# A change to a kernel

A Trainium2 kernel in Tile for eight cores. Each change is traced through the code before it is run; then its result is given, and at the end why.

## The inputs

From the reference program:

~~~python
D_MODEL = 1024
BATCH = 1
SEQ = 256
DEPTH = 2
DEC_BATCH = 1
DEC_SEQ = 2048
PAST_LEN = 512
GRID_W = 64
N_MIXERS = 2
N_CONV_LAYERS = (DEPTH + 1) // 2
N_NA_LAYERS = DEPTH // 2
CONV_WIDTH = D_MODEL
CONV_K = 31
N_HEADS = 16
HEAD_DIM = D_MODEL // N_HEADS
NA_WIDTH = N_HEADS * HEAD_DIM
NA_ROW_WIN = 8
NA_COL_WIN = 16
Q_BLOCK = 128
EPS = 1e-6
NEG_INF = -1e30
kernel_name = 'hybrid_conv_natten_prefix_dit_step'
_drawn_inputs = setup_float32
def setup_float32(seed: int = 0) -> dict:
    key = jax.random.key(0)
    ks = jax.random.split(key, 20)
    f32 = jnp.float32
    nrm = lambda k, shape, s: jax.random.normal(k, shape, f32) * s
    return {
        'x_prompt': nrm(ks[0], (BATCH, SEQ, D_MODEL), 1.0),
        'x_sample': nrm(ks[1], (DEC_BATCH, DEC_SEQ, D_MODEL), 1.0),
        'c': nrm(ks[2], (DEC_BATCH, D_MODEL), 1.0),
        'cache_k': nrm(ks[3], (DEC_BATCH, N_NA_LAYERS, PAST_LEN, N_HEADS, HEAD_DIM), 1.0),
        'cache_v': nrm(ks[4], (DEC_BATCH, N_NA_LAYERS, PAST_LEN, N_HEADS, HEAD_DIM), 1.0),
        'c_ctx': nrm(ks[5], (D_MODEL,), 1.0),
        'norm_g': 1.0 + nrm(ks[6], (DEPTH, D_MODEL), 0.02),
        'ada_w': nrm(ks[7], (DEPTH, D_MODEL, 3 * D_MODEL), 0.5 * D_MODEL ** -0.5),
        'ada_b': nrm(ks[8], (DEPTH, 3 * D_MODEL), 0.02),
        'conv_w_in': nrm(ks[9], (N_CONV_LAYERS, D_MODEL, 3 * CONV_WIDTH), D_MODEL ** -0.5),
        'conv_dw_w': nrm(ks[10], (N_CONV_LAYERS, CONV_K, CONV_WIDTH), CONV_K ** -0.5),
        'conv_dw_b': nrm(ks[11], (N_CONV_LAYERS, CONV_WIDTH), 0.02),
        'conv_ln_g': 1.0 + nrm(ks[12], (N_CONV_LAYERS, CONV_WIDTH), 0.02),
        'conv_ln_b': nrm(ks[13], (N_CONV_LAYERS, CONV_WIDTH), 0.02),
        'conv_w_out': nrm(ks[14], (N_CONV_LAYERS, CONV_WIDTH, D_MODEL), CONV_WIDTH ** -0.5),
        'na_w_in': nrm(ks[15], (N_NA_LAYERS, D_MODEL, 4 * NA_WIDTH), D_MODEL ** -0.5),
        'na_rpb': nrm(ks[16], (N_NA_LAYERS, N_HEADS, 2 * NA_ROW_WIN - 1, 2 * NA_COL_WIN - 1), 0.1),
        'na_w_out': nrm(ks[17], (N_NA_LAYERS, NA_WIDTH, D_MODEL), NA_WIDTH ** -0.5),
        'final_g': 1.0 + nrm(ks[18], (D_MODEL,), 0.02),
    }
def setup_float32(seed=0):
    import zlib
    import numpy as np
    out = dict(_drawn_inputs(seed))
    spreads = {}
    factors = {'cache_k': 5.229,
     'cache_v': 4.376,
     'norm_g': 2.965,
     'conv_dw_b': 8.0,
     'conv_ln_g': 8.0,
     'conv_ln_b': 8.0,
     'na_rpb': 64.0,
     'final_g': 8.202}
    for name, (base, spread) in spreads.items():
        noise = np.random.default_rng([zlib.crc32(name.encode()), seed]).standard_normal(out[name].shape)
        drawn = base * np.exp(spread * noise) if base else spread * noise
        out[name] = __import__('jax').numpy.asarray(drawn.astype(out[name].dtype))
    for name, factor in factors.items():
        out[name] = (out[name] * factor).astype(out[name].dtype)
    return out
def setup_inputs():
    return {k: jnp.asarray(v).astype(jnp.bfloat16) for k, v in setup_float32(0).items()}
~~~

## The kernel

This version passes the check below. Parts that the changes do not touch are left out, as marked.

~~~python
import ml_dtypes
import numpy as np
import concourse.bass as bass
from concourse import mybir
from concourse.libnrt import PhysicalAddress, logical_to_physical_core_id
from concourse.kernels.custom_comms.operand import get_peer_info
BF = mybir.dt.bfloat16
F32 = mybir.dt.float32
I32 = mybir.dt.int32
AF = mybir.ActivationFunctionType
OP = mybir.AluOpType
AX = mybir.AxisListType
CORES = ("core_a", "core_b", "hbm")
GROUPS = [list(range(8))]
EPS = 1e-6
XW = 352
CW = 320
TW = 288
ND = [12] * 7 + [6]
RT = [(0, 11), (4, 15), (12, 15), (20, 12)]
RTYPE = [0, 1, 1, 2]
TY_ROW = [(4, 11), (0, 15), (0, 12)]
COL0 = [0, 8, 24, 32]
TY_COL = [16, 8, 0]
CTYPE = [0, 1, 1, 2]
TYOFF = {}
# ... lines 27 to 31 left out
BTOT = _o
def input_shard_spec():
    return {
        "cache_k": (None, None, None, CORES, None),
        "cache_v": (None, None, None, CORES, None),
        "na_rpb": (None, CORES, None, None),
        "ada_w": (None, None, CORES),
        "ada_b": (None, CORES),
    }
def _mask_table():
# ... lines 42 to 44 left out
    for a in range(3):
        rt = reps_r[a]
        k0 = RT[rt][0]
        for b in range(3):
            nr = RT[rt][1]
            j = reps_c[b]
            nr = (nr + 3) // 4 * 4
            blk = np.full((8, 16, nr, 32), -1e30, np.float32)
            for qr in range(8):
                r = rt * 8 + qr
# ... lines 55 to 61 left out
            o = TYOFF[(a, b)]
            m[:, o:o + nr * 32] = blk.reshape(128, nr * 32)
    return m
def kernel(tc, ins, outs):
    nc = tc.nc
    V, S, T, G, SY = nc.vector, nc.scalar, nc.tensor, nc.gpsimd, nc.sync
    pid = nc.partition_id()
    ident_d = nc.inline_tensor(np.eye(128, dtype=ml_dtypes.bfloat16), name="c_ident")
    identf_d = nc.inline_tensor(np.eye(48, dtype=np.float32), name="c_identf")
    mask_d = nc.inline_tensor(_mask_table().astype(ml_dtypes.bfloat16), name="c_mask")
    edge = np.ones((8, 128, 2), np.float32)
    edge[0, :, 0] = 0
# ... lines 74 to 77 left out
    with st_all:
        P = st_all.enter_context(tc.tile_pool(name="persist", bufs=1))
        pss = ExitStack()
        PSX = [pss.enter_context(tc.tile_pool(name="ps", bufs=8, space=bass.MemoryType.PSUM, reuse_waits="tile"))]
        def ps(shape, dt=F32, name="ps"):
            return PSX[0].tile(shape, dt, name=name, tag="ps")
        x1T = P.tile([128, 8, TW], F32, name="x1T")
        AD = [P.tile([128, 2, 24], F32, name=f"AD{l}") for l in range(2)]
        GS = [P.tile([128, 2, 8], F32, name=f"GS{l}") for l in range(2)]
        vecs = P.tile([128, 48], F32, name="vecs")
        wnq = P.tile([128, 8, 4, 128], BF, name="wnq")
        h1 = [P.tile([128, 8, w], BF, name=f"h1{i}") for i, w in enumerate((128, 160))]
        OWN = [(0, 128), (128, 288)]
        ident = P.tile([128, 128], BF, name="ident")
        identf = P.tile([48, 48], F32, name="identf")
        ones = P.tile([128, 128], BF, name="ones")
        kcl = P.tile([128, 4, 128], BF, name="kcl")
        vc = P.tile([128, 4, 2, 65], BF, name="vc")
        edget = P.tile([128, 2], F32, name="edget")
        epst = P.tile([128, 1], F32, name="epst")
        warm2 = P.tile([128, 1], F32, name="warm2")
        l0s = ExitStack()
        L0 = l0s.enter_context(tc.tile_pool(name="l0", bufs=1))
        es = ExitStack()
        E = es.enter_context(tc.tile_pool(name="early", bufs=1))
        PE, DVE, ACT, SP = (mybir.EngineType.PE, mybir.EngineType.DVE, mybir.EngineType.Activation, mybir.EngineType.SP)
# ... lines 104 to 109 left out
        warm = E.tile([128, 1], F32, name="warm")
        cst = E.tile([16, 128], BF, name="cst")
        rowW = E.tile([124, 2, 128], BF, name="rowW")
        rowA = E.tile([48, 128], BF, name="rowA")
        adab = E.tile([2, 2, 384], BF, name="adab")
        xa = E.tile([128, 3, 1024], BF, name="xa")
        xn0 = E.tile([128, 3, 1024], BF, name="xn0")
        ssq = E.tile([128, 3], F32, name="ssq")
        csl = E.tile([16, 128], BF, name="csl")
        cT = E.tile([128, 2, 8], BF, name="cT")
        ag48 = [E.tile([48, 128], F32, name=f"ag48{l}") for l in range(2)]
        wdw = L0.tile([128, 248], F32, name="wdw")
        wdwb = L0.tile([128, 248], BF, name="wdwb")
        xT = L0.tile([128, 8, XW], BF, name="xT")
        xh = L0.tile([128, 8, XW], BF, name="xh")
        dg = [L0.tile([128, 31 - ND[m], 128], BF, name=f"dg{m}") for m in range(8)]
        adaw, agat = [], []
        def load_adaw(l):
            adaw.append(E.tile([128, 8, 384], BF, name="adaw", tag="adaw", bufs=1))
            SY.dma_start(out=adaw[l][:], in_=ins["ada_w"][l, :, :].rearrange("(k p) n -> p k n", p=128))
        def ada_rows(l):
            pa = ps([2, 384], name="pa")
            for k in range(8):
                T.matmul(pa[:], lhsT=cT[:, :, k], rhs=adaw[l][:, k, :], start=(k == 0), stop=(k == 7))
            return pa
        def ada_send(l, pa):
            arow = E.tile([2, 384], F32, name="arow", tag="arow", bufs=1)
            agat.append(E.tile([2, 8, 384], F32, name="agat", tag="agat", bufs=1))
            V.tensor_tensor(out=arow[:], in0=pa[:], in1=adab[:, l, :], op=OP.add)
            with tc.collective(replica_groups=GROUPS, shared_outs=[agat[l][:]], sems=1) as cc:
                inc = cc.remote_dma_broadcast_einops(agat[l][:], arow[:], remote_sem=cc.sems[0], repeat="R p f -> S p R f")
                cc.wait_inc(cc.sems[0], inc, acquire=[agat[l][:]])
        def ada_recv(l):
            for s in range(2):
                SY.dma_start(out=ag48[l][s * 24:(s + 1) * 24, :],
                             in_=agat[l][s:s + 1, :, :].rearrange("s r (m c) -> s (r m) c", c=128))
        def ada_params(l):
            pp = ps([128, 48], name="pp")
            T.matmul(pp[:], lhsT=ag48[l][:], rhs=identf[:], start=True, stop=True)
            V.tensor_copy(out=AD[l][:].rearrange("p a b -> p (a b)"), in_=pp[:])
            for s in range(2):
                V.scalar_tensor_tensor(out=GS[l][:, s, :], in0=AD[l][:, s, 8:16], scalar=1.0,
                                       in1=vecs[:, l * 8:(l + 1) * 8], op0=OP.add, op1=OP.mult)
        def diag_v(m, i0, i1):
            t0 = ND[m]
            wsl = wdwb[:, :].rearrange("p (t k) -> p t k", k=8)[:, t0 + i0:t0 + i1, m]
            V.tensor_tensor(out=dg[m][:, i0:i1, :], in0=ident[:].unsqueeze(1).to_broadcast([128, i1 - i0, 128]),
                            in1=wsl.unsqueeze(2).to_broadcast([128, i1 - i0, 128]), op=OP.mult)
        def diag_s(m, i0, i1):
            for i in range(i0, i1):
                t = ND[m] + i
                S.activation(out=dg[m][:, i, :], in_=ident[:], func=AF.Copy, scale=wdw[:, t * 8 + m:t * 8 + m + 1])
        def xpose(src, t):
            w = 128 if t < 2 else 96
            px = ps([128, 8, 128], BF, name="px")
            for k in range(8):
                T.transpose(px[:, k, 0:w], src[0:w, t, k * 128:(k + 1) * 128], ident[0:w, 0:w])
            return px
        with tc.manual_schedule(engines={PE, DVE, ACT, SP}):
            SY.dma_start(out=cst[0:8, :], in_=ins["c"].rearrange("o (k p) -> (o k) p", p=128))
            S.dma_start(out=cst[8:16, :], in_=ins["c_ctx"].rearrange("(k p) -> k p", p=128))
            S.dma_start(out=ident[:], in_=ident_d[:, :])
# ... lines 172 to 176 left out
            G.memset(xa[96:128, 2, :], 0.0)
            SY.dma_start(out=xa[:, 0:2, :], in_=xs[0, bass.ds(pid * 256, 256), :].rearrange("(t p) d -> p t d", p=128))
            SY.dma_start(out=xa[0:16, 2, :], in_=xs[0, bass.ds(pl * 256 + 240, 16), :])
            S.dma_start(out=xa[16:32, 2, :], in_=xs[0, bass.ds(pr * 256, 16), :])
            SY.dma_start(out=xa[32:48, 2, :], in_=xp[0, bass.ds(pl * 32 + 16, 16), :])
            S.dma_start(out=xa[48:80, 2, :], in_=xp[0, bass.ds(pid * 32, 32), :])
            SY.dma_start(out=xa[80:96, 2, :], in_=xp[0, bass.ds(pr * 32, 16), :])
            G.dma_start(out=rowA[0:16, :], in_=ins["norm_g"].rearrange("l (k p) -> (l k) p", p=128))
            for i, nm in enumerate(["conv_dw_b", "conv_ln_g", "conv_ln_b"]):
# ... lines 186 to 188 left out
            wa = L0.tile([128, 8, 1024], BF, name="wa", tag="w", bufs=3)
            wb = L0.tile([128, 8, 1024], BF, name="wb", tag="w", bufs=3)
            SY.dma_start(out=wb[:, :, 0:512], in_=wsrc[:, :, 1024:1536])
            V.memset(warm[:], 0.0)
            V.memset(ones[:], 1.0 / 1024)
# ... lines 194 to 209 left out
            ada_recv(0)
            SY.dma_start(out=wa[:, :, 0:512], in_=wsrc[:, :, 0:512])
            SY.dma_start(out=wb[:, :, 512:1024], in_=wsrc[:, :, 1536:2048])
            SY.dma_start(out=wa[:, :, 512:1024], in_=wsrc[:, :, 512:1024])
            load_adaw(1)
            wz = L0.tile([128, 8, 1024], BF, name="wz", tag="w", bufs=3)
            SY.dma_start(out=wz[:], in_=wsrc[:, :, 2048:3072])
            SY.dma_start(out=kcl[:], in_=ins["cache_k"][0, 0].rearrange("(a p) h d -> p a (h d)", p=128))
            G.memset(vc[:, :, :, 64:65], 1.0)
            for h in range(2):
                SY.dma_start(out=vc[:, :, h, 0:64], in_=ins["cache_v"][0, 0, :, h, :].rearrange("(a p) d -> p a d", p=128))
            V.tensor_tensor_reduce(out=xn0[:, 1, :], in0=xa[:, 1, :], in1=xa[:, 1, :], scale=1.0, scalar=0.0, op0=OP.mult, op1=OP.add,
                                   accum_out=ssq[:, 1:2])
            for t in (0, 2):
# ... lines 224 to 240 left out
            for k in range(8):
                for s, (a, b) in enumerate([(0, 288), (288, 352)]):
# ... lines 243 to 245 left out
                    else:
                        V.tensor_scalar(out=h0[:, k, a:b], in0=xh[:, k, a:b], scalar1=GS[0][:, s, k:k + 1],
                                        scalar2=AD[0][:, s, k:k + 1], op0=OP.mult, op1=OP.add)
            for a, e in [(0, 0), (272, 1), (288, 0), (336, 1)]:
                V.tensor_scalar_mul(h0[:, :, a:a + 16], h0[:, :, a:a + 16], edget[:, e:e + 1])
# ... lines 251 to 257 left out
        u = L0.tile([128, 8, XW], BF, name="u")
        v = L0.tile([128, 8, CW], BF, name="v")
        zs = L0.tile([128, 8, CW], BF, name="zs")
        vq = L0.tile([128, 8, CW], BF, name="vq")
        pcs, accs = {}, {}
        def ab(m):
            pa_ = ps([128, XW], name="pa_")
            pb_ = ps([128, XW], name="pb_")
            for k in range(8):
                T.matmul(pb_[:], lhsT=wb[:, k, m * 128:(m + 1) * 128], rhs=h0[:, k, :], start=(k == 0), stop=(k == 7))
            for k in range(8):
                T.matmul(pa_[:], lhsT=wa[:, k, m * 128:(m + 1) * 128], rhs=h0[:, k, :], start=(k == 0), stop=(k == 7))
            sg = L0.tile([128, XW], F32, name="sg", tag="sg", bufs=2)
            S.activation(out=sg[:], in_=pb_[:], func=AF.Tanh, scale=0.5)
            V.scalar_tensor_tensor(out=u[:, m, :], in0=sg[:], scalar=1.0, in1=pa_[:], op0=OP.add, op1=OP.mult)
        def conv(m):
            pc = ps([128, CW], name="pc")
            pcs[m] = pc
            for i, t in enumerate(range(ND[m], 31)):
                T.matmul(pc[:], lhsT=dg[m][:, i, :], rhs=u[:, m, 1 + t:1 + t + CW], start=(t == ND[m]), stop=(t == 30))
        def tap(m, t):
            if t == 0:
                accs[m] = L0.tile([128, CW], F32, name="acc", tag="acc", bufs=3)
                V.tensor_scalar(out=accs[m][:], in0=u[:, m, 1:1 + CW], scalar1=wdw[:, m:m + 1], scalar2=vecs[:, 16 + m:17 + m],
                                op0=OP.mult, op1=OP.add)
            else:
                V.scalar_tensor_tensor(out=accs[m][:], in0=u[:, m, 1 + t:1 + t + CW], scalar=wdw[:, t * 8 + m:t * 8 + m + 1],
                                       in1=accs[m][:], op0=OP.mult, op1=OP.add)
        def taps(m):
            for i in range(6):
                if m > 0:
                    tap(m - 1, 6 + i)
                if m < 8:
                    tap(m, i)
        def vfin(m):
            V.tensor_tensor(out=v[:, m, :], in0=pcs[m][:], in1=accs[m][:], op=OP.add)
        def vsq(m):
            S.activation(out=vq[:, m, :], in_=v[:, m, :], func=AF.Square)
        def diag_g(m, i0, i1):
            for i in range(i0, i1):
                t = ND[m] + i
                G.tensor_scalar_mul(dg[m][:, i, :], ident[:], wdw[:, t * 8 + m:t * 8 + m + 1])
        def stats(k):
            T.matmul(pmu[:], lhsT=ones[:], rhs=v[:, k, :], start=(k == 0), stop=(k == 7))
            T.matmul(pms[:], lhsT=ones[:], rhs=vq[:, k, :], start=(k == 0), stop=(k == 7))
        mu = L0.tile([128, CW], F32, name="mu")
        mu2 = rs1 = None
        r1t = L0.tile([128, TW], F32, name="r1t")
        sq1 = vq
        t2 = u
        HALF = [((0, 128), [(0, 0, 128, 0, 16)]),
                ((128, CW), [(0, 0, 128, 128, 144), (1, 160, 192, 256, 304)])]
        pzs, t1s, pos, xns = {}, {}, {}, {}
        def zmm(hf, m0, nm):
            a, b = HALF[hf][0]
            pz = ps([128, nm, b - a], name="pz")
            for i in range(nm):
                for k in range(8):
                    T.matmul(pz[:, i, :], lhsT=wz[:, k, (m0 + i) * 128:(m0 + i + 1) * 128], rhs=h0[:, k, 16 + a:16 + b],
                             start=(k == 0), stop=(k == 7))
            pzs[(hf, m0)] = (pz, nm)
        def zsil(hf, m0):
            a, b = HALF[hf][0]
            pz, nm = pzs.pop((hf, m0))
            S.activation(out=zs[:, m0:m0 + nm, a:b], in_=pz[:], func=AF.Silu)
        def ln_sub(hf, k0):
            a, b = HALF[hf][0]
            t1 = L0.tile([128, 4, b - a], F32, name="t1", tag=f"t1{hf}", bufs=2)
            t1s[(hf, k0)] = t1
            V.tensor_tensor(out=t1[:], in0=v[:, k0:k0 + 4, a:b], in1=mu[:, a:b].unsqueeze(1).to_broadcast([128, 4, b - a]), op=OP.subtract)
        def ln_mul(hf, k0):
            a, b = HALF[hf][0]
            t1 = t1s[(hf, k0)]
            V.tensor_tensor(out=t1[:], in0=t1[:], in1=rs1[:, a:b].unsqueeze(1).to_broadcast([128, 4, b - a]), op=OP.mult)
        def ln_silu(hf, k):
            a, b = HALF[hf][0]
            S.activation(out=t2[:, k, a:b], in_=t1s[(hf, k // 4 * 4)][:, k % 4, :], func=AF.Silu, scale=vecs[:, 24 + k:25 + k],
                         bias=vecs[:, 32 + k:33 + k])
        def zmul(hf, k0):
            a, b = HALF[hf][0]
            V.tensor_tensor(out=zs[:, k0:k0 + 4, a:b], in0=t2[:, k0:k0 + 4, a:b], in1=zs[:, k0:k0 + 4, a:b], op=OP.mult)
        def outproj(hf, m):
            (a, b), segs = HALF[hf]
            po = ps([128, b - a], name="po")
            for k in range(8):
                T.matmul(po[:], lhsT=wo[:, k, m * 128:(m + 1) * 128], rhs=zs[:, k, a:b], start=(k == 0), stop=(k == 7))
            for s, c0, c1, d, x0 in segs:
                V.scalar_tensor_tensor(out=x1T[:, m, d:d + c1 - c0], in0=po[:, c0:c1], scalar=AD[0][:, s, 16 + m:17 + m],
                                       in1=xT[:, m, x0:x0 + c1 - c0], op0=OP.mult, op1=OP.add)
        def sq(hf, m0, nm, eng):
            d0, d1 = OWN[hf]
            xv = x1T[:, m0:m0 + nm, d0:d1]
            if eng is S:
                S.activation(out=sq1[:, m0:m0 + nm, d0:d1], in_=xv, func=AF.Square)
            else:
                eng.tensor_tensor(out=sq1[:, m0:m0 + nm, d0:d1], in0=xv, in1=xv, op=OP.mult)
        def norm_r(hf):
            d0, d1 = OWN[hf]
            pq = ps([128, TW], name="pq")
            for k in range(8):
                T.matmul(pq[:, d0:d1], lhsT=ones[:], rhs=sq1[:, k, d0:d1], start=(k == 0), stop=(k == 7))
            S.activation(out=r1t[:, d0:d1], in_=pq[:, d0:d1], func=AF.Abs_reciprocal_sqrt, bias=epst[:, 0:1])
        def norm_x(hf, k0):
            d0, d1 = OWN[hf]
            xn = xns[(hf, k0)] = u[:, k0:k0 + 4, d0:d1]
            V.tensor_tensor(out=xn, in0=x1T[:, k0:k0 + 4, d0:d1],
                            in1=r1t[:, d0:d1].unsqueeze(1).to_broadcast([128, 4, d1 - d0]), op=OP.mult)
        def norm_h(hf, k):
            d0, d1 = OWN[hf]
            xn = xns[(hf, k // 4 * 4)]
            for s, (a, b) in enumerate([(d0, min(d1, 256)), (256, d1)]):
                if b <= a:
                    continue
                if k % 4 == 3 and s == 0:
                    S.activation(out=h1[hf][:, k, a - d0:b - d0], in_=xn[:, k % 4, a - d0:b - d0], func=AF.Identity,
                                 scale=GS[1][:, s, k:k + 1], bias=AD[1][:, s, k:k + 1])
                else:
                    V.tensor_scalar(out=h1[hf][:, k, a - d0:b - d0], in0=xn[:, k % 4, a - d0:b - d0], scalar1=GS[1][:, s, k:k + 1],
                                    scalar2=AD[1][:, s, k:k + 1], op0=OP.mult, op1=OP.add)
        def gather(i):
            with tc.collective(replica_groups=GROUPS, shared_outs=[H[i][:]], sems=1) as cc:
                inc = cc.remote_dma_broadcast_einops(H[i][:].rearrange("p r k t -> p r (k t)"), h1[i][:].rearrange("p k t -> p (k t)"),
                                                     remote_sem=cc.sems[0], repeat="R p f -> S p R f")
                cc.wait_inc(cc.sems[0], inc, acquire=[H[i][:]])
        with tc.manual_schedule(engines={PE, DVE, ACT}):
            pmu = ps([128, CW], name="pmu")
            pms = ps([128, CW], name="pms")
            for m in range(8):
# ... lines 386 to 405 left out
                if m == 3:
# ... lines 407 to 409 left out
                    R = hrs.enter_context(tc.tile_pool(name="hr", bufs=1, side="right", reuse_waits="tile"))
                    H = [R.tile([128, 8, 8, w], BF, name=f"H{i}") for i, w in enumerate((128, 160))]
                    tb = R.tile([16, 37, 48], BF, name="tb")
                    G.memset(tb[:], 0.0)
                    rsrc = ins["na_rpb"]
                    for q in range(16):
                        SY.dma_start(out=tb[q:q + 1, 4:34, q + 1:q + 32], in_=rsrc.rearrange("o h a c -> o (h a) c"))
                    base = R.tile([128, 2, 720], BF, name="base")
                    for r in range(8):
                        for h in range(2):
                            SY.dma_start(out=base[r * 16:(r + 1) * 16, h, :],
                                         in_=tb[:, 15 * h + 7 - r:15 * h + 22 - r, :].rearrange("q a b -> q (a b)"))
            wo = L0.tile([128, 8, 1024], BF, name="wo", tag="w", bufs=3)
            SY.dma_start(out=wo[:], in_=wosrc)
            nsrc = ins["na_w_in"][0].rearrange("(k p) (g n) -> p k g n", p=128, g=4)
            for g in range(4):
                SY.dma_start(out=wnq[:, :, g, :], in_=nsrc[:, :, g, bass.ds(pid * 128, 128)])
            vsq(6)
            conv(7)
# ... lines 429 to 437 left out
            mu2 = L0.tile([128, XW], F32, name="mu2", tag="sg", bufs=2)
            rs1 = L0.tile([128, XW], F32, name="rs1", tag="sg", bufs=2)
# ... lines 440 to 443 left out
            for a, b in ((0, 128), (128, CW)):
                V.scalar_tensor_tensor(out=mu2[:, a:b], in0=mu2[:, a:b], scalar=-1.0, in1=pms[:, a:b], op0=OP.mult, op1=OP.add)
                S.activation(out=rs1[:, a:b], in_=mu2[:, a:b], func=AF.Abs_reciprocal_sqrt, bias=epst[:, 0:1])
            S.activation(out=warm2[:], in_=rs1[:, 128:129], func=AF.Silu)
            ln_mul(0, 0)
            ln_sub(0, 4)
            ln_mul(0, 4)
            for k0 in (0, 4):
                zsil(0, k0)
                for k in range(k0, k0 + 4):
                    ln_silu(0, k)
            ln_sub(1, 0)
            ln_mul(1, 0)
            zmul(0, 0)
            ln_sub(1, 4)
            zmul(0, 4)
            ln_mul(1, 4)
            for m in range(4):
                outproj(0, m)
            for k in range(8):
                ln_silu(1, k)
            S.activation(out=warm2[:], in_=t2[:, 7, 128:129], func=AF.Abs_reciprocal_sqrt, scale=0.0, bias=epst[:, 0:1])
            sq(0, 0, 4, V)
            for m in range(4, 8):
                outproj(0, m)
            sq(0, 4, 2, S)
            sq(0, 6, 2, V)
            norm_r(0)
            zmm(1, 6, 2)
            S.activation(out=warm2[:], in_=r1t[:, 0:1], func=AF.Silu)
            norm_x(0, 0)
            norm_x(0, 4)
            for k in range(8):
                norm_h(0, k)
            gather(0)
            for m0 in range(0, 8, 2):
                zsil(1, m0)
                if m0 % 4 == 2:
                    zmul(1, m0 - 2)
            for m in range(8):
                outproj(1, m)
                if m % 2:
                    sq(1, m - 1, 2, S)
                if m == 5:
                    S.activation(out=warm2[:], in_=sq1[:, 5, 128:129], func=AF.Abs_reciprocal_sqrt, scale=0.0, bias=epst[:, 0:1])
            norm_r(1)
            norm_x(1, 0)
            for k in range(4):
                norm_h(1, k)
            norm_x(1, 4)
            for k in range(4, 8):
                norm_h(1, k)
            S.activation(out=warm2[:], in_=r1t[:, 128:129], func=AF.Silu)
            gather(1)
        l0s.close()
        pss.close()
        PS = pss.enter_context(tc.tile_pool(name="psa", bufs=2, space=bass.MemoryType.PSUM, reuse_waits="tile"))
        M = st_all.enter_context(tc.tile_pool(name="mid", bufs=1, reuse_waits="tile"))
        PW = (128, 96, 64)
        JP = [(0, 0), (0, 64), (1, 0), (2, 0)]
        GT = [M.tile([128, 8, w], BF, name=f"GT{i}") for i, w in enumerate(PW)]
        GR = [M.tile([128, 8, w], BF, name=f"GR{i}") for i, w in enumerate(PW)]
        x1k = [M.tile([128, 1024], BF, name=f"x1k{i}") for i in range(3)]
        GBS = M.tile([128, 1024], BF, name="GBS")
        GBP = M.tile([96, 1024], BF, name="GBP")
        FG = M.tile([128, 1024], BF, name="FG")
        X1C = [(0, 0), (1, 0), (1, 96)]
        def x1c(p, a, b):
            i, o = X1C[p]
            return h1[i][:, :, o + a:o + b]
        for j in range(4):
            p, o = JP[j]
            for w in range(4):
                G.tensor_copy(out=x1c(p, o + w * 16, o + w * 16 + 16), in_=x1T[:, :, w * 64 + j * 16:w * 64 + j * 16 + 16])
        G.tensor_copy(out=x1c(1, 64, 96), in_=x1T[:, :, 256:288])
        l1s = ExitStack()
        r2s = ExitStack()
        R2 = r2s.enter_context(tc.tile_pool(name="r2", bufs=1, side="right", reuse_waits="tile"))
        L1 = l1s.enter_context(tc.tile_pool(name="l1", bufs=1, reuse_waits="tile"))
        wno = M.tile([128, 8, 1024], BF, name="wno")
        biasT = M.tile([128, 2, BTOT], BF, name="biasT")
        for h in range(2):
            SY.dma_start(out=biasT[:, h, :], in_=mask_d[:, :])
        def bias_sum(h, a):
            r0, nr = TY_ROW[a]
            for b in range(3):
                o = TYOFF[(a, b)]
                dst = biasT[:, h, o:o + nr * 32].rearrange("p (r c) -> p r c", c=32)
                srcv = base[:, h, :].rearrange("p (r c) -> p r c", c=48)[:, r0:r0 + nr, TY_COL[b]:TY_COL[b] + 32]
                V.tensor_tensor(out=dst, in0=dst, in1=srcv, op=OP.add)
        nosrc = ins["na_w_out"][0].rearrange("(k p) n -> p k n", p=128)
        for k in range(0, 8, 4):
            SY.dma_start(out=wno[:, k:k + 4, :], in_=nosrc[:, k:k + 4, :])
        Kca = [L1.tile([128, 512], BF, name=f"Kca{h}") for h in range(2)]
        for h in range(2):
            G.memset(Kca[h][64:128, :], 0.0)
            G.memset(Kca[h][64:65, :], 1.0)
        Qa = [L1.tile([128, 4, 4, 128], BF, name=f"Qa{h}") for h in range(2)]
        MM = [L1.tile([128, 128], BF, name=f"MM{i}") for i in range(4)]
        for t_ in MM:
            G.memset(t_[:], 0.0)
        KT = L1.tile([128, 2048], BF, name="KT")
        Kb = [L1.tile([128, 4, 32, 32], BF, name=f"Kb{h}") for h in range(2)]
        ZT = L1.tile([128, 2048], BF, name="ZT")
        ZP = L1.tile([128, 256], BF, name="ZP")
        QP = [L1.tile([128, 256], BF, name=f"QP{h}") for h in range(2)]
        for h in range(2):
            G.memset(QP[h][64 - h * 64:128 - h * 64, :], 0.0)
        KP = L1.tile([128, 256], BF, name="KP")
        VP = L1.tile([128, 2, 2, 65], BF, name="VP")
        kv = L1.tile([128, 2, 2, 128], BF, name="kv")
        Vn = R2.tile([128, 16, 2, 65], BF, name="Vn")
        Vb = L1.tile([128, 4, 8, 2, 65], BF, name="Vb")
        G.memset(Vn[:, :, :, 64:65], 1.0)
        G.memset(VP[:, :, :, 64:65], 1.0)
        for h in range(2):
            G.memset(Qa[h][64:128, :, :, :], 0.0)
            G.memset(Kb[h][64:128, :, :, :], 0.0)
            G.memset(Kb[h][64:65, :, :, :], 1.0)
        HP = R2.tile([128, 8, 8, 32], BF, name="HP")
        HPf = HP[:].rearrange("p k r t -> p k (r t)")
        def halfview(t, a):
            return t.rearrange("p (r a c) -> p r a c", a=2, c=128)[:, :, a, :]
        def proj(g, rhs, n):
            p = PS.tile([128, 512], F32, name="pqk", tag="s", bufs=3)
            for k in range(8):
                T.matmul(p[:, 0:n], lhsT=wnq[:, k, g, :], rhs=rhs(k), start=(k == 0), stop=(k == 7))
            return p
        def kproj(a, i):
            p = proj(1, lambda k: H[a][:, 4 * i:4 * i + 4, k, 0:128], 512)
            S.copy(halfview(KT[:, :], a)[:, 4 * i:4 * i + 4, :], p[:].rearrange("p (r c) -> p r c", c=128))
            for h in range(2):
                for j in range(4):
                    src = KT[h * 64:(h + 1) * 64, :].rearrange("p (r a w c) -> p r a w c", a=2, w=2, c=64)
                    dst = Kb[h][0:64, j, :, :].rearrange("p (r a w) c -> p r a w c", a=2, w=2)
                    V.tensor_copy(out=dst[:, 4 * i:4 * i + 4, a, :, :], in_=src[:, 4 * i:4 * i + 4, a, :, COL0[j]:COL0[j] + 32])
        def qproj(a, i):
            p = proj(0, lambda k: H[a][:, 4 * i:4 * i + 4, k, 0:128], 512)
            for r in range(4):
                rr = 4 * i + r
                pin = p[:, r * 128:(r + 1) * 128].rearrange("p (w j c) -> p j w c", w=2, j=4)
                q0 = (rr % 2) * 64 + a * 32
                for h in range(2):
                    dst = Qa[h][0:64, :, rr // 2, q0:q0 + 32].rearrange("p j (w c) -> p j w c", w=2)
                    if i:
                        S.mul(dst, pin[h * 64:(h + 1) * 64], 0.125)
                    else:
                        V.tensor_scalar_mul(dst, pin[h * 64:(h + 1) * 64], 0.125)
        def zproj1(a, i):
            p = proj(3, lambda k: H[a][:, 4 * i:4 * i + 4, k, 0:128], 512)
            S.activation(out=halfview(ZT[:, :], a)[:, 4 * i:4 * i + 4, :], in_=p[:].rearrange("p (r c) -> p r c", c=128), func=AF.Silu)
        def vproj(a, r):
            tag = ("o", "d", "f", "d")[r % 4]
            p = PS.tile([128, 512], F32, name="pvv", tag=tag, bufs=2 if tag == "d" else 1)[:, 0:128]
            for k in range(8):
                T.matmul(p[:], lhsT=H[a][:, r, k, 0:128], rhs=wnq[:, k, 2, :], start=(k == 0), stop=(k == 7))
            S.copy(Vn[:, 2 * r + a, :, 0:64], p[:].rearrange("p (h d) -> p h d", h=2))
        def vblocks(a):
            for j in range(4):
                for w in range(2):
                    src = Vn[w * 64 + COL0[j]:w * 64 + COL0[j] + 32, a::2, :, :]
                    SY.dma_start(out=Vb[(2 * a + w) * 32:(2 * a + w + 1) * 32, j, :, :, :], in_=src)
        A = l1s.enter_context(tc.tile_pool(name="attn", bufs=2, reuse_waits="tile"))
        st = {}
        def geo(i):
            u, h = i // 2, i % 2
            j, rt = u // 4, u % 4
            k0, nr = RT[rt]
            return u, h, j, rt, k0, nr, TYOFF[(RTYPE[rt], CTYPE[j])], (nr + 3) // 4
        def a_score(i, which):
            u, h, j, rt, k0, nr, o, nch = geo(i)
            t = PS.tile([128, 512], F32, name="s" + which, tag="s", bufs=3)
            if which == "c":
                T.matmul(t[:], lhsT=Qa[h][:, j, rt, :], rhs=Kca[h][:], start=True, stop=True)
            else:
                T.matmul(t[:, 0:nr * 32], lhsT=Qa[h][:, j, rt, :], rhs=Kb[h][:, j, k0:k0 + nr, :].rearrange("p r c -> p (r c)"),
                         start=True, stop=True)
            st[("s" + which, i)] = t
        def a_max1(i):
            m2 = A.tile([128, 1], F32, name="m2", bufs=4)
            V.tensor_reduce(out=m2[:], in_=st.pop(("sc", i))[:], axis=AX.X, op=OP.max, negate=True)
            st[("m2", i)] = m2
        def a_max2(i):
            u, h, j, rt, k0, nr, o, nch = geo(i)
            W = nr * 32
            mm = MM[i % 4]
            tt = A.tile([128, 480], BF, name="tt", bufs=2)
            V.tensor_tensor_reduce(out=tt[:, 0:W], in0=st.pop(("sl", i))[:, 0:W], in1=biasT[:, h, o:o + W], scale=-1.0,
                                   scalar=st.pop(("m2", i))[:], op0=OP.add, op1=OP.min, accum_out=mm[:, 0:1])
            st[("mm", i)] = mm
        def qrow(i):
            u, h, j, rt, k0, nr, o, nch = geo(i)
            return Qa[h][:, j, rt, :]
        def a_mrow(i):
            pn = PS.tile([128, 128], F32, name="pn", tag="m", bufs=1)
            T.matmul(pn[:], lhsT=st.pop(("mm", i))[:], rhs=ident[:], start=True, stop=True)
            S.copy(qrow(i)[64:65, :], pn[0:1, :])
        def a_exp(i, between):
            u, h, j, rt, k0, nr, o, nch = geo(i)
            lc = PS.tile([128, 4, 128], F32, name="lc", tag="d", bufs=2)
            for c_ in range(nch):
                T.matmul(lc[:, c_, :], lhsT=biasT[:, h, o + c_ * 128:o + c_ * 128 + 128], rhs=ident[:], start=True, stop=False)
                T.matmul(lc[:, c_, :], lhsT=Kb[h][:, j, k0 + 4 * c_:k0 + 4 * c_ + 4, :].rearrange("p r c -> p (r c)"), rhs=qrow(i),
                         start=False, stop=True)
            pl_ = A.tile([128, 4, 128], BF, name="pl_", bufs=3)
# ... lines 649 to 651 left out
            cc_ = PS.tile([128, 4, 128], F32, name="cc", tag="d", bufs=2)
            for c_ in range(4):
                T.matmul(cc_[:, c_, :], lhsT=Kca[h][:, c_ * 128:(c_ + 1) * 128], rhs=qrow(i), start=True, stop=True)
            pcx = A.tile([128, 4, 128], BF, name="pcx", bufs=3)
            S.activation(out=pcx[:], in_=cc_[:], func=AF.Exp)
            st[("p", i)] = (pl_, pcx)
        def a_av(i):
            u, h, j, rt, k0, nr, o, nch = geo(i)
            if h == 0:
                st[("po", u)] = PS.tile([128, 2, 65], F32, name="po2", tag="o", bufs=1)
            po2 = st[("po", u)]
            pl_, pcx = st.pop(("p", i))
            for c_ in range(nch):
                T.matmul(po2[:, h, :], lhsT=pl_[:, c_, :], rhs=Vb[:, j, k0 // 4 + c_, h, :], start=(c_ == 0), stop=False)
            for c_ in range(4):
                T.matmul(po2[:, h, :], lhsT=pcx[:, c_, :], rhs=vc[:, c_, h, :], start=False, stop=(c_ == 3))
        def a_norm1(po2):
            rc = A.tile([128, 2], F32, name="rc", bufs=4)
            V.reciprocal(out=rc[:], in_=po2[:, :, 64])
            return rc
        def a_norm2(po2, rc):
            at = A.tile([128, 128], BF, name="at", bufs=3)
            V.tensor_tensor(out=at[:].rearrange("p (h d) -> p h d", h=2), in0=po2[:, :, 0:64],
                            in1=rc[:].unsqueeze(2).to_broadcast([128, 2, 64]), op=OP.mult)
            return at
        def a_pt(u):
            pt = PS.tile([128, 128], BF, name="pt", tag="m", bufs=1)
            T.transpose(pt[:], st.pop(("at", u))[:], ident[:])
            st[("pt", u)] = pt
        def a_gate(u, half):
            j, rt = u // 4, u % 4
            pt = st[("pt", u)]
            r = 2 * rt + half
            z = ZT[:, r * 256:(r + 1) * 256].rearrange("p (r c) -> p r c", c=64)[:, :, j * 16:(j + 1) * 16]
            pp, o = JP[j]
            V.tensor_tensor(out=GT[pp][:, r, o:o + 64].rearrange("p (r c) -> p r c", c=16),
                            in0=pt[:, half * 64:(half + 1) * 64].rearrange("p (r c) -> p r c", c=16), in1=z, op=OP.mult)
        def p_scores(t):
            d = st.setdefault(("pr", t), {})
            sp = PS.tile([128, 2, 256], F32, name="sp", tag="s", bufs=3)
            for h in range(2):
                T.matmul(sp[:, h, :], lhsT=QP[h][:, t * 128:(t + 1) * 128], rhs=KP[:], start=True, stop=True)
            d["s"] = sp
        def p_softmax(t):
            d = st[("pr", t)]
            d["p"] = []
            mx = A.tile([128, 2], F32, name="mx", bufs=4)
            V.tensor_reduce(out=mx[:], in_=d["s"][:], axis=AX.X, op=OP.max, negate=True)
            for h in range(2):
                pp_ = A.tile([128, 256], BF, name="pp_", bufs=4)
                S.activation(out=pp_[:], in_=d["s"][:, h, :], func=AF.Exp, bias=mx[:, h:h + 1])
                d["p"].append(pp_)
        def p_tr(t):
            d = st[("pr", t)]
            ptp = PS.tile([128, 4, 128], BF, name="ptp", tag="d", bufs=2)
            for h in range(2):
                for c_ in range(2):
                    T.transpose(ptp[:, 2 * h + c_, :], d["p"][h][:, c_ * 128:(c_ + 1) * 128], ident[:])
            d["t"] = A.tile([128, 4, 128], BF, name="pts", bufs=1)
            S.copy(d["t"][:], ptp[:])
        def p_av(t):
            d = st[("pr", t)]
            po2 = PS.tile([128, 2, 65], F32, name="pp2", tag="f", bufs=1)
            for h in range(2):
                for c_ in range(2):
                    T.matmul(po2[:, h, :], lhsT=d["t"][:, 2 * h + c_, :], rhs=VP[:, c_, h, :], start=(c_ == 0), stop=(c_ == 1))
            d["at"] = a_norm2(po2, a_norm1(po2))
        def p_out(t):
            d = st.pop(("pr", t))
            pt = PS.tile([128, 128], BF, name="pt", tag="m", bufs=1)
            T.transpose(pt[:], d["at"][:], ident[:])
            V.tensor_tensor(out=GT[1][:, 4 * t:4 * t + 4, 64:96], in0=pt[:].rearrange("p (r c) -> p r c", r=4),
                            in1=ZP[:, t * 128:(t + 1) * 128].rearrange("p (r c) -> p r c", r=4), op=OP.mult)
        def a2a(i):
            with tc.collective(replica_groups=GROUPS, shared_outs=[GR[i][:]], sems=1) as cc:
                inc = cc.remote_dma_broadcast_einops(GR[i][:], GT[i][:], remote_sem=cc.sems[0], rearrange="R p S f -> S p R f")
                cc.wait_inc(cc.sems[0], inc, acquire=[GR[i][:]])
        def cache_send():
            with tc.collective(replica_groups=GROUPS, shared_outs=[kvg[:]], sems=1) as cc:
                inc = cc.remote_dma_broadcast_einops(kvg[:], kv[:].rearrange("p t g c -> p (t g c)"),
                                                     remote_sem=cc.sems[0], repeat="R p f -> S p R f")
                cc.wait_inc(cc.sems[0], inc, acquire=[kvg[:]])
            for t in range(2):
                for g in range(2):
                    SY.dma_start(out=outs[2 + g][0, 0, t * 128:(t + 1) * 128].rearrange("p (r h) d -> p r (h d)", h=2),
                                 in_=kvg[:, :, t * 256 + g * 128:t * 256 + (g + 1) * 128])
        bcs = []
        for i in range(3):
            bc = R2.tile([128, 8, 128], BF, name="bc", tag="bc", bufs=1)
            bcs.append(bc)
            if i == 2:
                G.tensor_copy(out=bc[:], in_=vecs[:, 40:48].unsqueeze(2).to_broadcast([128, 8, 128]))
            else:
                n0 = (128, 64)[i]
                G.tensor_copy(out=bc[:, :, 0:n0], in_=AD[1][:, 0, 16:24].unsqueeze(2).to_broadcast([128, 8, n0]))
                if i == 1:
                    G.tensor_copy(out=bc[:, :, 64:96], in_=AD[1][:, 1, 16:24].unsqueeze(2).to_broadcast([128, 8, 32]))
        def row_vec(i):
            dst, w = ((GBS, 128), (GBP, 96), (FG, 128))[i]
            for hh in range(2):
                p = PS.tile([128, 512], F32, name="prv", tag=("o", "f")[hh], bufs=1)
                for m in range(4):
                    T.matmul(p[0:w, m * 128:(m + 1) * 128], lhsT=bcs[i][:, hh * 4 + m, 0:w], rhs=ident[:], start=True, stop=True)
                S.copy(dst[:, hh * 512:(hh + 1) * 512], p[0:w, :])
        def x1_rows(i):
            p = PS.tile([128, 8, 128], BF, name="px1", tag="d", bufs=2)
            w = PW[i]
            for m in range(8):
                T.transpose(p[0:w, m, :], x1c(i, 0, w)[:, m, :], ident[:])
            for hh in range(2):
                c = slice(hh * 512, (hh + 1) * 512)
                V.tensor_copy(out=x1k[i][0:w, c], in_=p[0:w, hh * 4:hh * 4 + 4, :].rearrange("p m c -> p (m c)")) if not hh else \
                    S.copy(x1k[i][0:w, c], p[0:w, hh * 4:hh * 4 + 4, :].rearrange("p m c -> p (m c)"))
        def kvproj(t, g):
            p = PS.tile([128, 512], F32, name="pvv", tag=("o", "f")[g], bufs=1)[:, 0:128]
            for k in range(8):
                T.matmul(p[:], lhsT=HPf[:, k, t * 128:(t + 1) * 128], rhs=wnq[:, k, 1 + g, :], start=(k == 0), stop=(k == 7))
            V.tensor_copy(out=kv[:, t, g, :], in_=p[:])
            if g == 1:
                V.tensor_copy(out=VP[:, t, :, 0:64], in_=kv[:, t, 1, :].rearrange("p (h d) -> p h d", h=2))
        kvg = L1.tile([128, 8, 512], BF, name="kvg")
        with tc.manual_schedule(engines={PE, DVE, ACT}):
            pk = PS.tile([128, 512], BF, name="pk", tag="d", bufs=2)
            for a in range(4):
                T.transpose(pk[:, a * 128:(a + 1) * 128], kcl[:, a, :], ident[:])
            for h in range(2):
                V.tensor_copy(out=Kca[h][0:64, :], in_=pk[h * 64:(h + 1) * 64, :])
            for i in range(2):
                kproj(0, i)
                bias_sum(i, 0)
            for r in range(8):
                vproj(0, r)
            vblocks(0)
            for i in range(2):
                qproj(0, i)
                bias_sum(i, 1)
            for i in range(2):
                zproj1(0, i)
                bias_sum(i, 2)
            for r in range(8):
                V.tensor_copy(out=HP[:, :, r, :], in_=H[1][:, r, :, 128:160])
            for i in range(2):
                kproj(1, i)
            p = proj(3, lambda k: HPf[:, k, :], 256)
            S.activation(out=ZP[:], in_=p[:, 0:256], func=AF.Silu)
            for i in range(2):
                zproj1(1, i)
            S.activation(out=warm2[:], in_=epst[:], func=AF.Exp)
            p = proj(1, lambda k: HPf[:, k, :], 256)
            S.copy(KP[:], p[:, 0:256])
            p = proj(0, lambda k: HPf[:, k, :], 256)
            for h in range(2):
                S.mul(QP[h][h * 64:(h + 1) * 64, :], p[h * 64:(h + 1) * 64, 0:256], 0.125)
            for i in range(2):
                qproj(1, i)
            for r in range(4):
                vproj(1, r)
            p_scores(0)
            p_scores(1)
            p_softmax(0)
            p_softmax(1)
            for r in range(4, 8):
                vproj(1, r)
            vblocks(1)
            for w in "cl":
                a_score(0, w)
            a_max1(0)
            a_max2(0)
            row_vec(0)
            a_score(1, "c")
            a_max1(1)
            row_vec(1)
            a_score(1, "l")
            a_max2(1)
            for g in range(2):
                kvproj(0, g)
            a_mrow(0)
            row_vec(2)
            for g in range(2):
                kvproj(1, g)
            cache_send()
        r2s.close()
        hrs.close()
        F = st_all.enter_context(tc.tile_pool(name="fin", bufs=1, side="right", reuse_waits="tile"))
        GB = (GBS, GBP, GBS)
        ov = outs[1][0].rearrange("(r w j c) d -> j w c r d", r=8, w=4, j=4)
        fin = {}
        YGS = [F.tile([PW[i], 8, 1024], BF, name=f"YG{i}") for i in range(3)]
        for t_ in YGS[1:]:
            G.memset(t_[:], 0.0)
        def f_begin(p):
            fin[p] = dict(y1=F.tile([128, 1024], F32, name="y1", tag="y1", bufs=2), y2=F.tile([128, 1024], F32, name="y2", tag="y2", bufs=1), ss=F.tile([128, 3], F32, name="ss", tag="ss", bufs=2),
                          y=F.tile([128, 1024], BF, name="Y", tag="Y", bufs=2))
        def f_mm(p, hh, k0, k1, tag):
            w = PW[p]
            if k0 == 0:
                fin[p][hh] = PS.tile([128, 512], F32, name="pf", tag=tag, bufs=3 if tag == "s" else 1)
            for k in range(k0, k1):
                T.matmul(fin[p][hh][0:w, :], lhsT=GR[p][:, k, :], rhs=wno[:, k, hh * 512:(hh + 1) * 512], start=(k == 0), stop=(k == 7))
        def f_evac(p, hh, late=True):
            w, d = PW[p], fin[p]
            c = slice(hh * 512, (hh + 1) * 512)
            V.tensor_tensor(out=d["y1"][0:w, c], in0=d[hh][0:w, :], in1=GB[p][0:w, c], op=OP.mult)
            (V if p else G).tensor_tensor(out=d["y1"][0:w, c], in0=d["y1"][0:w, c], in1=x1k[p][0:w, c], op=OP.add)
            if late:
                f_sq(p, hh)
        def f_sq(p, hh):
            w, d = PW[p], fin[p]
            c = slice(hh * 512, (hh + 1) * 512)
            S.activation(out=d["y"][0:w, c], in_=d["y1"][0:w, c], func=AF.Square, accum_out=d["ss"][0:w, hh:hh + 1])
            (V if p else G).tensor_tensor(out=d["y2"][0:w, c], in0=d["y1"][0:w, c], in1=FG[0:w, c], op=OP.mult)
        def f_norm(p):
            w, d = PW[p], fin[p]
            ss = d["ss"]
            (V if p else G).tensor_tensor(out=ss[0:w, 2:3], in0=ss[0:w, 0:1], in1=ss[0:w, 1:2], op=OP.add)
            if p > 0:
                S.activation(out=ss[0:w, 2:3], in_=ss[0:w, 2:3], func=AF.Abs_reciprocal_sqrt, scale=1.0 / 1024, bias=epst[0:w, 0:1])
                return
            x, y, t = d["n"] = [F.tile([128, 1], F32, name=f"nr{i}") for i in range(3)]
            G.tensor_scalar(out=x[0:w], in0=ss[0:w, 2:3], scalar1=1.0 / 1024, scalar2=EPS, op0=OP.mult, op1=OP.add)
        def f_newton(p):
            w, d = PW[p], fin[p]
            ss = d["ss"]
            x, y, t = d["n"]
            V.tensor_scalar(out=t[0:w].bitcast(I32), in0=x[0:w].bitcast(I32), scalar1=1, scalar2=None, op0=OP.arith_shift_right)
            G.tensor_scalar(out=y[0:w].bitcast(I32), in0=t[0:w].bitcast(I32), scalar1=-1, scalar2=0x5f3759df, op0=OP.mult, op1=OP.add)
            for it in range(3):
                G.tensor_tensor(out=t[0:w], in0=y[0:w], in1=y[0:w], op=OP.mult)
                G.tensor_tensor(out=t[0:w], in0=t[0:w], in1=x[0:w], op=OP.mult)
                G.tensor_scalar(out=t[0:w], in0=t[0:w], scalar1=-0.5, scalar2=1.5, op0=OP.mult, op1=OP.add)
                G.tensor_tensor(out=y[0:w] if it < 2 else ss[0:w, 2:3], in0=t[0:w], in1=y[0:w], op=OP.mult)
        def f_out(p):
            w, d = PW[p], fin[p]
            for hh in range(2):
                c = slice(hh * 512, (hh + 1) * 512)
                if hh:
                    S.activation(out=d["y"][0:w, c], in_=d["y2"][0:w, c], func=AF.Copy, scale=d["ss"][0:w, 2:3])
                else:
                    V.tensor_scalar_mul(d["y"][0:w, c], d["y2"][0:w, c], d["ss"][0:w, 2:3])
        def f_bcast(p):
            YG, w = YGS[p], PW[p]
            with tc.collective(replica_groups=GROUPS, shared_outs=[YG[0:w, :, :]], sems=1) as cc:
                i1 = cc.remote_dma_broadcast_einops(YG[0:w, :, :], fin[p]["y"][0:w, :], remote_sem=cc.sems[0], repeat="R p f -> S p R f")
                cc.wait_inc(cc.sems[0], i1, acquire=[YG[0:w, :, :]])
# ... lines 896 to 908 left out
        def f_store(p):
            YG = YGS[p]
            for j in range(4):
                if JP[j][0] == p:
                    for ww in range(4):
                        o = JP[j][1] + ww * 16
                        SY.dma_start(out=ov[j, ww], in_=YG[o:o + 16, :, :])
            if p == 1:
                SY.dma_start(out=outs[0][0].rearrange("(r p) d -> p r d", p=32), in_=YG[64:96, :, :])
        with tc.manual_schedule(engines={PE, DVE, ACT}):
            a_score(2, "c")
            a_score(2, "l")
            NI = 32
            for i in range(NI + 4):
# ... lines 923 to 927 left out
                if i < NI:
                    a_exp(i, (lambda: a_pt(u - 2)) if i % 2 == 0 and 0 <= u - 2 < 16 else None)
                elif i % 2 == 0 and 0 <= u - 2 < 16:
                    a_pt(u - 2)
                if i + 2 < NI:
                    a_max1(i + 2)
                if i % 2 == 1 and 0 <= u - 1 < 16:
                    st[("at", u - 1)] = a_norm2(st[("po", u - 1)], a_norm1(st.pop(("po", u - 1))))
                if i + 2 < NI:
                    a_max2(i + 2)
                if i % 2 == 0 and 0 <= u - 2 < 16:
                    a_gate(u - 2, 0)
                    a_gate(u - 2, 1)
# ... lines 941 to 998 left out
~~~

## The check

Each version is built for the chip and then run in the instruction-level simulator with its race detector on. The run must end, and the outputs must be finite and agree with the reference within bounds. A version can fail by a data race, a semaphore race, a deadlock, NaN or inf, wrong values, a read of memory that it has not written, or a refusal by the build. The simulator fills memory that was never written with NaN and refuses most reads of bytes that still belong to an earlier tile. Tile gives a tile its slot at its first write; tiles of one tag take their slots in the order in which the code first writes them, while other ready work may be reordered; a deadlock over slots is found when the kernel is built.

## Change 1, to the kernel above

~~~diff
--- before.py
+++ after.py
@@ -522,18 +522,19 @@
         L1 = l1s.enter_context(tc.tile_pool(name="l1", bufs=1, reuse_waits="tile"))
         wno = M.tile([128, 8, 1024], BF, name="wno")
         biasT = M.tile([128, 2, BTOT], BF, name="biasT")
-        for h in range(2):
-            SY.dma_start(out=biasT[:, h, :], in_=mask_d[:, :])
+        SY.dma_start(out=biasT[:, 0, :], in_=mask_d[:, :])
         def bias_sum(h, a):
             r0, nr = TY_ROW[a]
             for b in range(3):
                 o = TYOFF[(a, b)]
                 dst = biasT[:, h, o:o + nr * 32].rearrange("p (r c) -> p r c", c=32)
                 srcv = base[:, h, :].rearrange("p (r c) -> p r c", c=48)[:, r0:r0 + nr, TY_COL[b]:TY_COL[b] + 32]
-                V.tensor_tensor(out=dst, in0=dst, in1=srcv, op=OP.add)
+                src0 = biasT[:, 0, o:o + nr * 32].rearrange("p (r c) -> p r c", c=32)
+                V.tensor_tensor(out=dst, in0=src0, in1=srcv, op=OP.add)
+                if h and nr % 4:
+                    e = slice(o + nr * 32, o + nr * 32 + 32)
+                    V.tensor_copy(out=biasT[:, 1, e], in_=biasT[:, 0, e])
         nosrc = ins["na_w_out"][0].rearrange("(k p) n -> p k n", p=128)
-        for k in range(0, 8, 4):
-            SY.dma_start(out=wno[:, k:k + 4, :], in_=nosrc[:, k:k + 4, :])
         Kca = [L1.tile([128, 512], BF, name=f"Kca{h}") for h in range(2)]
         for h in range(2):
             G.memset(Kca[h][64:128, :], 0.0)
@@ -778,16 +779,18 @@
                 V.tensor_copy(out=Kca[h][0:64, :], in_=pk[h * 64:(h + 1) * 64, :])
             for i in range(2):
                 kproj(0, i)
-                bias_sum(i, 0)
+                bias_sum(1 - i, 0)
             for r in range(8):
                 vproj(0, r)
             vblocks(0)
+            for k in range(0, 8, 4):
+                SY.dma_start(out=wno[:, k:k + 4, :], in_=nosrc[:, k:k + 4, :])
             for i in range(2):
                 qproj(0, i)
-                bias_sum(i, 1)
+                bias_sum(1 - i, 1)
             for i in range(2):
                 zproj1(0, i)
-                bias_sum(i, 2)
+                bias_sum(1 - i, 2)
             for r in range(8):
                 V.tensor_copy(out=HP[:, :, r, :], in_=H[1][:, r, :, 128:160])
             for i in range(2):
~~~

### Trace

1. The hunks in order.
   - Hunk 1a: the two-trip mask DMA becomes one DMA into `biasT[:, 0, :]`; `biasT[:, 1, :]` loses its DMA writer.
   - Hunk 1b: `bias_sum(h, a)` takes `in0` from `biasT[:, 0, ...]` for either h. For h = 1 with `nr % 4` nonzero, a `V.tensor_copy` of 32 columns is added.
   - Hunk 1c: the two `wno` DMAs leave the place after `nosrc`.
   - Hunk 2a: `bias_sum(i, a)` becomes `bias_sum(1 - i, a)` at three call sites.
   - Hunk 2b: the `wno` DMAs now follow `vblocks(0)` inside `manual_schedule(engines={PE, DVE, ACT})`.
   - No PSUM bank, explicit semaphore, pool or tile shape changes.

2. Order of the bias sums. With a = 0, trip i = 0 calls `bias_sum(1, 0)`, and trip i = 1 calls `bias_sum(0, 0)`. The first reads half 0 and writes half 1. The second has `dst` and `src0` on the same columns of half 0, so it runs in place. Is half 0 still the bare mask when h = 1 reads it? Only the DMA and the h = 0 calls write half 0. The h = 0 call for a given a comes one trip later, and it touches only the columns `o:o + nr * 32` of that a. For a = 1 the order is `bias_sum(1, 1)`, `bias_sum(0, 1)`; for a = 2 it is `bias_sum(1, 2)`, `bias_sum(0, 2)`. DVE is one of the manually scheduled engines, so its stream keeps this order. Half 1 therefore receives mask + base[1], not mask + base[0] + base[1].

3. Do the blocks of different a overlap, so that `bias_sum(0, 0)` could alter columns that `bias_sum(1, 1)` later reads? The `TYOFF` construction is left out. The printed `_mask_table` lines write `m[:, o:o + nr * 32]` after rounding nr up to 12, 16 or 12, and `a_exp` reads `nch` chunks of 128 columns from o. Each block is thus used at its padded width. An overlap would already lose mask columns of the earlier block in the table. In the passing version each sum stays inside its own block and both halves use the same offsets. The unseen lines are not touched, and padded widths are what the printed uses call for.

4. Coverage of half 1, now that no DMA fills it. `TY_ROW` gives nr = 11, 15, 12.
   - a = 0: the sum writes columns o to o + 352, and `nr % 4` = 3. The copy writes o + 352 to o + 384, which is 12 rows of 32 and 3 chunks of 128.
   - a = 1: the sum writes 480 columns, `nr % 4` = 3, and the copy adds columns 480 to 512, which is 4 chunks.
   - a = 2: 12 % 4 = 0, with no copy; the sum writes 384 columns, which is 3 chunks.
   
   Every trip b = 0, 1, 2 repeats this at its own o.

5. Which columns of half 1 are read? `a_max2` reads `biasT[:, h, o:o + W]` with W = nr * 32 from `RT`. For rt = 0, 1, 2, 3 that is nr 11, 15, 15, 12 with `RTYPE` 0, 1, 1, 2, which matches `TY_ROW`. `a_exp` reads `o + c_ * 128` for `c_ < nch`, with nch 3, 4, 4, 3. The last column read is o + 384, o + 512, o + 512 or o + 384. Each equals the end of what step 4 writes. No read reaches a column without a writer, and any alignment gap between blocks would have no reader.

6. Is the pad value right? For h = 1, e is `slice(o + nr * 32, o + nr * 32 + 32)`, and it is copied from half 0. No h = 0 sum writes that row, because its `dst` stops at `o + nr * 32`. The source is therefore the mask's pad, the very bytes the old second DMA delivered. The copy is bf16 to bf16, so a value such as -1e30 rounded to bf16 is kept.

7. Numerics of the sum itself. Before, half 1 was `mask + base[:, 1]` with both inputs bf16 and output bf16. Now `src0` holds the same mask bytes and `srcv` still uses `base[:, h, :]`. The result has the same operands and the same single rounding. Half 0 is unchanged.

8. Legality. `V.tensor_tensor` has two SBUF inputs, `biasT[:, 0, ...]` and `base[:, h, ...]`, both starting at partition 0. The Trainium skill's VectorE page ties its hang between two Vector instructions to inputs that start in different quadrants; these share quadrant 0. Shapes are [128, nr, 32] for out, in0 and in1. The added copy is [128, 32] in SBUF on both sides, with no overlap between source and destination. Column offsets count whole bf16 elements. `h and nr % 4` works on Python integers.

9. Ordering of the new accesses. The DMA write of half 0 is now followed by a DVE read from the h = 1 call. Tile records this read-after-write and makes DVE wait on that DMA. Next, DVE reads half 0 in `bias_sum(1, a)` and then writes it in `bias_sum(0, a)`. Could the later write overtake the earlier read? Both are instructions of one strict FIFO engine. The VectorE page says a next op that is held does not start until the pipe empties, and warns that this does not make a same-engine read-after-write safe. Here the pair is a write after a read, and Tile tracks that access pair too. No new read-after-write between two DVE instructions appears: the pad copy reads columns that only the DMA wrote.

10. Consumers of half 1. `a_max2(1)` on DVE and the `a_exp` matmuls on PE read what DVE wrote. The PE reads of the pad row used to depend on a DMA and now depend on `V.tensor_copy`; Tile's dependency tracking produces that wait. The earliest `a_max2` is item 0, after `vblocks(1)`. By then all six `bias_sum` calls stand earlier in the DVE stream, so nothing is read before its sum in program order.

11. `base` for h = 1 is now needed first. It is filled by sixteen SY DMAs issued at `m == 3` in the earlier section, from `tb`, which G.memset and SY DMAs fill. None of these waits on an attention-phase DVE instruction. Does an earlier DVE wait close a cycle? DVE waits for SP work whose sources are inputs and `tb` only, so the chain ends there. `hrs.close()` still comes after the last sum.

12. The moved `wno` DMAs. `nosrc` is still defined above the `Kca` line, so the name exists at the new site. The loop gives k = 0 and 4, filling `wno[:, 0:4, :]` and `wno[:, 4:8, :]`, all eight k slices. The printed reader is `f_mm`, defined and called after this section, so its trace order still follows the writes. SP is not in the manual set there, and `vblocks(0)` beside it issues SY DMAs in the same way.

13. Does a later first write of `wno` move its slot or deadlock? It is a single tile of its own tag in `M`, with `bufs=1`, so no other tile contends for the slot. `GT`, `GBS` and `x1k` in the same pool are also first written late, and none shares its tag. The DMA waits on released `l0` tiles, whose users all come earlier. On SP, if `vblocks(0)` is ahead, it waits for `Vn`, produced by PE, ACT and GpSimd work that does not need `wno`. The queue therefore drains. No tile grows, so no space sum arises.

14. Weighing. Swapped call order, pad coverage, removed DMA and moved load all agree with the printed reads. The riskiest new access is the PE read of `biasT[:, 1, o + c_ * 128 ...]` in the pad row, which no DMA fills now. It is closed by `V.tensor_copy(out=biasT[:, 1, e], in_=biasT[:, 0, e])` together with `bias_sum(1 - i, ...)`. What remains uncertain is the unprinted `TYOFF` spacing. The forecast is that the version passes.

Verdict before the run: it passes the check (chance of passing: 95 in 100).

### Result

The version passed the check.

## Why change 1 passed

A near version read memory that it had not written, or went out of bounds:

~~~text
concourse.bass_interp.WorkerFailure: Worker process crashed during simulation: 1 (exit code 1), 2 (exit code 1), 3 (exit code 1), 4 (exit code 1), 5 (exit code 1), 6 (exit code 1), 7 (exit code 1), 8 (exit code 1)
Worker 1 raised RuntimeError: Attempt to read data for sbuf tensor biasT_1470 (id: 102) accessed memory that's potentially conflicting with
- dg6_152 (line 125, id: 45)
(The other workers' errors are in this exception's `raised`, and on stderr.)
~~~

From that version to this one:

~~~diff
--- before.py
+++ after.py
@@ -532,4 +532,7 @@
                 src0 = biasT[:, 0, o:o + nr * 32].rearrange("p (r c) -> p r c", c=32)
                 V.tensor_tensor(out=dst, in0=src0, in1=srcv, op=OP.add)
+                if h and nr % 4:
+                    e = slice(o + nr * 32, o + nr * 32 + 32)
+                    V.tensor_copy(out=biasT[:, 1, e], in_=biasT[:, 0, e])
         nosrc = ins["na_w_out"][0].rearrange("(k p) n -> p k n", p=128)
         Kca = [L1.tile([128, 512], BF, name=f"Kca{h}") for h in range(2)]
~~~

The easiest place to break is the padded row of half 1. The change drops the DMA that filled `biasT[:, 1, :]`, and the h = 1 sum writes only `nr * 32` columns: 352 of 384 for nr = 11 and 480 of 512 for nr = 15. `a_exp` reads `biasT[:, h, o + c_ * 128:o + c_ * 128 + 128]` for `nch` chunks, with `nch` from `(nr + 3) // 4`, so it reads the full 384 or 512 columns.

The line that keeps this right is `V.tensor_copy(out=biasT[:, 1, e], in_=biasT[:, 0, e])`, under `if h and nr % 4:`. It fills the last 32 columns of each such block with the mask's own pad, which no sum alters. nr = 12 needs no copy.

The near version differs only in lacking that copy. Its run stopped on a read of `biasT_1470` in bytes that still counted as `dg6_152`, an earlier tile of the closed `l0` pool. The reading instruction is not named; it is likely the `a_exp` matmul, since `a_max2` stops at `o + W`. The rule, a refusal to read bytes of an earlier tile, comes from the check and the message.

The values hold because `bias_sum(1 - i, a)` runs h = 1 before half 0 is summed in place.

On a chip. No chip run of this version is shown, and a pass in the simulator leaves that open.

The trace in hindsight. The forecast was right. Steps 4 to 6 decided it: they compared the written columns of half 1 with those read in `a_exp` and named the pad copy as the closing line. Step 2 closed the other real risk, the reading of half 0 before its in-place sum. Steps 3 and 5 lean on the left-out `TYOFF` lines for block spacing; the pass, with values in bounds, settles that doubt for the simulator. Step 13 leans on the printed allocation for the later `wno` load; the pass shows that it neither deadlocks nor races there.

To carry over. When a DMA that filled a whole tile is replaced by computed writes, compare the columns now written with the widest read, including reads rounded up to whole chunks, and check that any shared source is read before it is updated in place.
